# A change to a kernel

A Trainium2 kernel in Tile. Each change is traced through the code before it is run; then its result is given, and at the end why.

## The inputs

From the reference program:

~~~python
D_MODEL = 1024
BATCH = 1
SEQ = 128
DEPTH = 2
DEC_BATCH = 1
DEC_SEQ = 512
PAST_LEN = 128
GRID_W = 64
FNET_GROUPS = 4
FNET_GDIM = 64
FNET_WIDTH = FNET_GROUPS * FNET_GDIM
RET_HEADS = 6
RET_DK = 64
RET_DV = 64
HG_HEADS = 6
HG_DK = 64
HG_DV = 64
RET_WIDTH = RET_HEADS * RET_DV
HG_WIDTH = HG_HEADS * HG_DV
MIX_WIDTH = FNET_WIDTH + RET_WIDTH + HG_WIDTH
IN_SIZES = (FNET_WIDTH,
            RET_HEADS * RET_DK, RET_HEADS * RET_DK, RET_WIDTH, RET_WIDTH,
            HG_HEADS * HG_DK, HG_HEADS * HG_DK, HG_HEADS * HG_DK, HG_WIDTH, HG_WIDTH)
IN_WIDTH = sum(IN_SIZES)
D_FF = -(-(8 * D_MODEL) // (3 * 256)) * 256
CHUNK = 64
ROPE_BASE = 10000.0
LN_EPS = 1e-5
N_MOD = 6
ALPHA = (2 * DEPTH) ** 0.25
BETA = (8 * DEPTH) ** -0.25
kernel_name = "hybrid_fnet_retnet_hgrn2_diffusion_step"
_drawn_inputs = setup_inputs
def setup_inputs(seed: int = 0) -> dict:
    key = jax.random.key(seed)
    ks = jax.random.split(key, 17)
    f32 = jnp.float32
    def nrm(k, shape, s):
        return s * jax.random.normal(k, shape, f32)
    base_decay = np.log(-np.log(1.0 - 2.0 ** (-5.0 - np.arange(RET_HEADS))))
    return {
        "x_prompt": nrm(ks[0], (BATCH, SEQ, D_MODEL), 1.0),
        "x_sample": nrm(ks[1], (DEC_BATCH, DEC_SEQ, D_MODEL), 1.0),
        "c": nrm(ks[2], (DEC_BATCH, D_MODEL), 1.0),
        "state_ret": nrm(ks[3], (DEC_BATCH, DEPTH, 2, RET_HEADS, RET_DK, RET_DV), 0.5),
        "state_hgrn": nrm(ks[4], (DEC_BATCH, DEPTH, 2, HG_HEADS, HG_DK, HG_DV), 0.5),
        "c_ctx": nrm(ks[5], (D_MODEL,), 1.0),
        "w_mod": nrm(ks[6], (DEPTH, D_MODEL, N_MOD * D_MODEL), 0.5 * D_MODEL ** -0.5),
        "b_mod": nrm(ks[7], (DEPTH, N_MOD * D_MODEL), 0.02),
        "w_in": nrm(ks[8], (DEPTH, D_MODEL, IN_WIDTH), D_MODEL ** -0.5),
        "w_out": nrm(ks[9], (DEPTH, MIX_WIDTH, D_MODEL), BETA * MIX_WIDTH ** -0.5),
        "ret_log_decay": jnp.asarray(base_decay, f32) + nrm(ks[10], (DEPTH, 2, RET_HEADS), 0.05),
        "hg_lower_bound": nrm(ks[11], (2, DEPTH, HG_HEADS * HG_DK), 1.0),
        "ln_g": 1.0 + nrm(ks[12], (DEPTH, 2, D_MODEL), 0.02),
        "ln_b": nrm(ks[13], (DEPTH, 2, D_MODEL), 0.02),
        "w_gate": nrm(ks[14], (DEPTH, D_MODEL, D_FF), D_MODEL ** -0.5),
        "w_up": nrm(ks[15], (DEPTH, D_MODEL, D_FF), D_MODEL ** -0.5),
        "w_down": nrm(ks[16], (DEPTH, D_FF, D_MODEL), BETA * D_FF ** -0.5),
    }
def setup_inputs(seed=0):
    import zlib
    import numpy as np
    out = dict(_drawn_inputs(seed))
    spreads = {}
    factors = {'state_ret': 7.103, 'state_hgrn': 169.257}
    for name, (base, spread) in spreads.items():
        noise = np.random.default_rng([zlib.crc32(name.encode()), seed]).standard_normal(out[name].shape)
        drawn = base * np.exp(spread * noise) if base else spread * noise
        out[name] = __import__('jax').numpy.asarray(drawn.astype(out[name].dtype))
    for name, factor in factors.items():
        out[name] = (out[name] * factor).astype(out[name].dtype)
    return out
~~~

## The kernel

This version passes the check below. Parts that the changes do not touch are left out, as marked.

~~~python
from collections import deque
from contextlib import ExitStack
import concourse.bass as bass
import concourse.tile as tile
from concourse import mybir
from concourse._compat import with_exitstack
F32 = mybir.dt.float32
F32R = mybir.dt.float32r
BF16 = mybir.dt.bfloat16
U8 = mybir.dt.uint8
AF = mybir.ActivationFunctionType
ALU = mybir.AluOpType
L = 2
D = 1024
T = 640
NK = 8
NFF = 22
GROUPS = (((0, 4), (4, 4), (8, 4), (12, 4), (16, 6)), ((0, 4), (4, 4), (8, 4), (12, 4), (16, 6)))
ALPHA = float((2 * L) ** 0.25)
EPS = 1e-5
P = dict(pf=(0,), hf=0, hf4=2, vr0=1.0, vr=3.0, ew=5, lm=0, beg=12.0, dve=7.9, pace0=2.8, pace1=2.4, pace2=3.0, r=6.5, b=6.5, lev=2.4, v=6.1, hn=2.9, mixm=6.0, co=3.5, rco=4.0, rcs=3.0, norm=3.0)
HALVES = ((0, 256), (256, 384))
HH = (slice(0, 512), slice(512, 1024))
SWAP16 = [i ^ 16 for i in range(32)]
def pick(t2, p0, p1, off, dims):
    b = t2[p0:p1, 0:1]
    return bass.AP(b.tensor, b.offset + off, [list(list(b.ap)[0])] + [list(d) for d in dims])
class Slots:
    def __init__(self):
        self.rings, self.idle, self.held, self.size, self.n = {}, {}, {}, {}, 0
    def add(self, pool, kind, size, n, own=False):
        for i in range(n):
            self.rings[self.n] = (pool.ring(size, name=f"{kind}_{i}"), own)
            self.idle.setdefault(kind, deque()).append((self.n, self.n))
            self.n += 1
        self.size[kind] = size // 4
    def drop(self, *kinds):
        for kind in kinds:
            self.idle[kind] = deque(e for e in self.idle[kind] if not self.rings[e[1]][1])
    def lasting(self, kind):
        return [e for e in self.idle[kind] if not self.rings[e[1]][1]]
    def move(self, kind, to):
        e = self.lasting(kind)[0]
        self.idle[kind].remove(e)
        self.idle.setdefault(to, deque()).append(e)
        self.size[to] = self.size[kind]
    def view(self, kind, i, name, shape, dt):
        t = self.rings[i][0].tile([128, self.size[kind]], dt, name=name)
        n = 1
        for d in shape[1:]:
            n *= d
        v = t[:, 0:n]
        if len(shape) > 2:
            ax = "abcd"[:len(shape) - 1]
            v = v.rearrange(f"p ({' '.join(ax)}) -> p {' '.join(ax)}", **dict(zip(ax, shape[1:])))
        self.held[id(v)] = (kind, i, v)
        return v
    def get(self, kind, name, shape, dt=F32):
        assert self.idle[kind], f"no {kind} for {name}: {[n for n in self.names(kind)]}"
        return self.view(kind, self.idle[kind].popleft()[1], name, shape, dt)
    def names(self, kind):
        return [str(v.tensor.name) for k, i, v in self.held.values() if k == kind]
    def again(self, t, name, shape, dt=F32):
        kind, i, _ = self.held.pop(id(t))
        return self.view(kind, i, name, shape, dt)
    def rot(self, kind, name, shape, dt=F32):
        i = self.idle[kind].popleft()[1]
        self.idle[kind].append((self.n, i))
        v = self.view(kind, i, name, shape, dt)
        del self.held[id(v)]
        return v
    def free(self, *tiles):
        for t in tiles:
            kind, i, _ = self.held.pop(id(t))
            self.n += 1
            self.idle[kind].append((self.n, i))
    def oldest(self, kinds):
        return min((k for k in kinds if self.idle.get(k)), key=lambda k: self.idle[k][0])
    def can(self, **need):
        return all(sum(len(self.idle.get(c, ())) for c in (("wh", "vh") if k == "W" else (k,))) >= (n() if callable(n) else n)
                   for k, n in need.items())
class Order:
    def __init__(self):
        self.now = 0.0
        self.threads = []
    def pe(self, us):
        self.now += us
    def start(self, gen):
        self.threads.append([gen, 0.0, None])
# ... lines 90 to 103 left out
    def due(self, most=6):
        while most > 0 and self.step():
            most -= 1
    def finish(self):
        while self.threads:
            if not self.step():
                t = [th[1] for th in self.threads if th[1] > self.now]
                assert t, "threads wait for each other"
                self.now = min(t)
class Kernel:
    def __init__(self, ctx, tc, a, outs):
        self.tc, self.nc, self.a, self.outs = tc, tc.nc, a, outs
        nc = tc.nc
        PS = bass.MemoryType.PSUM
        self.const = ctx.enter_context(tc.tile_pool(name="const", bufs=1))
        self.wp = ctx.enter_context(tc.tile_pool(name="wp", bufs=1))
        self.actp = ctx.enter_context(tc.tile_pool(name="actp", bufs=1))
        self.psp = ctx.enter_context(tc.tile_pool(name="psp", bufs=8, space=PS))
        dram = ctx.enter_context(tc.tile_pool(name="dram", bufs=1, space=bass.MemoryType.DRAM))
# ... lines 123 to 129 left out
        self.xd = dram.tile([T, D], F32, name="xd")
        self.gd = dram.tile([L, 2, 2, D], F32, name="gd")
        c = self.const
        def load(name, shape, eng=nc.gpsimd):
            t = c.tile(list(shape), F32, name=name)
            eng.dma_start(t, a[name])
            return t
# ... lines 137 to 139 left out
        self.bonesr = c.tile([128, 128], F32R, name="bonesr")
# ... lines 141 to 145 left out
        self.mhalf = c.tile([128, 1], F32, name="mhalf")
        nc.vector.memset(self.mhalf, -0.5)
        self.epsc = c.tile([128, 1], F32, name="epsc")
        nc.vector.memset(self.epsc, EPS)
        self.jb = c.tile([128, 512], BF16, name="jb")
        self.modV = c.tile([128, L, 6, 2, NK], F32, name="modV")
        self.vT = c.tile([128, 32], F32, name="vT")
    def ps(self, name):
        return self.psp.tile([128, 512], F32, tag="ps", name=name, bufs=8)
    def ax(self, name, dt=F32R):
        return self.get("ax", name, (128, T), dt)
    def hts(self, name):
        return [self.actp.tile([128, NK, T], F32R, tag=f"hT{i}", name=f"{name}{i}", bufs=1) for i in range(2)]
    def split(self, raw, hi, lo, eng=None):
        self.nc.scalar.copy(hi, raw)
        (eng or self.nc.vector).tensor_tensor(lo, raw, hi.bitcast(F32), ALU.subtract)
    def loadw(self, src, kind=None, eng=None):
        kind = kind or self.mem.oldest(("wh", "vh"))[0]
        raw = self.mem.rot("wr", "wraw", (128, 1024))
        self.nc.sync.dma_start(raw, src)
        hi, lo = self.get(kind + "h", "whi", (128, 1024), F32R), self.get(kind + "l", "wlo", (128, 1024), F32R)
        self.split(raw, hi, lo, eng)
        return hi, lo
    def mm3(self, out, lh, ll, rh, rl, first, last):
        mm = self.nc.tensor.matmul
        mm(out, lh, rh, start=first, stop=False)
        mm(out, lh, rl, start=False, stop=False)
        mm(out, ll, rh, start=False, stop=last)
    def fm_half(self, w, hT, h, name):
        ps = self.ps(name)
        c0, n = HALVES[h]
        for k in range(NK):
            ks = slice(k * 128, (k + 1) * 128)
            self.mm3(ps[:, :n], w[0][:, ks], w[1][:, ks], hT[0][:, k, c0:c0 + n], hT[1][:, k, c0:c0 + n],
                     k == 0, k == NK - 1)
        return ps
    def silu_c(self, rp):
        nc = self.nc
        cvec = self.cvec
        cs = rp.tile([128, NK, 32], F32, name="cs")
        nc.vector.memset(cs, 0.0)
        csg = rp.tile([128, NK, 2], F32, name="csg")
        nc.scalar.activation(out=csg, in_=cvec, func=AF.Sigmoid)
        nc.vector.tensor_tensor(cs[:, :, 0:2], csg, cvec, ALU.mult)
        return cs
    def modulation0_k(self, ps, cs, wm, k):
        for j in range(4):
            c0 = 512 * (k % 2) + 128 * j
            self.nc.tensor.matmul(ps[32 * j:32 * j + 32, 0:128], cs[:, k, :], wm[:, c0:c0 + 128],
                                  start=(k == 0), stop=(k == NK - 1), tile_position=(0, 32 * j))
    def modulation0_rows(self, rp, ps):
        rows = rp.tile([128, 128], F32, tag="mrows", name="mrows", bufs=2)
        self.nc.vector.tensor_copy(rows, ps[:, 0:128])
        return rows
    def modulation0(self, rows, q):
        nc = self.nc
        pt = self.ps("modpt")
        nc.tensor.transpose(pt[:, 0:128], rows, self.ident)
        ks = slice(2 * q, 2 * q + 2)
        for w in range(2):
            src = pt[:, 0:128].rearrange("p (w b s) -> p w s b", w=2, b=2)[:, w, 0:2, :]
            nc.vector.tensor_tensor(self.modV[:, 0, w, :, ks], src,
                                    self.bmf[:, 0, w, ks].unsqueeze(1).to_broadcast([128, 2, 2]), ALU.add)
        v = self.modV[:, 0, 1, :, ks]
        nc.vector.tensor_scalar(v, v, 1.0, None, ALU.add)
    def modulation(self, l, which, pace, dve):
# ... lines 212 to 217 left out
        acc = self.const.tile([128, 6, 2, 2, NK], F32, name="acc", tag="acc", bufs=1)
        ahead, tails = deque(), deque()
        def load(h, n, k):
            wt = again(wts.popleft(), "wm", (128, 512))
            wts.append(wt)
            r0 = (which[n] * NK + k) * 128
            keep(nc.sync.dma_start(wt, self.a["w_modT"][l, r0:r0 + 128, h * 512:(h + 1) * 512]))
            ahead.append((h, n, k, wt))
        def finish_tails(left):
            while len(tails) > left:
                t, d = tails.popleft()
                keep(nc.scalar.activation(out=t, in_=t, func=AF.Copy, accum_out=d))
        for h in range(2):
            for s in range(2):
                csb[s] = again(csb[s], "csb", (128, 512))
                nc.sync.dma_start(csb[s], self.a["crow"][s, h * 512:(h + 1) * 512].unsqueeze(0).to_broadcast([128, 512]))
                if dve:
                    j = again(wts.popleft(), "junk", (128, 512))
# ... lines 236 to 258 left out
        for n, w in enumerate(which):
            v = self.modV[:, l, w] if w not in (2, 5) else acc[:, n, 0]
            nc.vector.tensor_tensor(v, acc[:, n, 0], acc[:, n, 1], ALU.add)
            nc.vector.tensor_tensor(v, v, self.bmf[:, l, w].unsqueeze(1).to_broadcast([128, 2, NK]), ALU.add)
            if w in (1, 4):
                nc.vector.tensor_scalar(v, v, 1.0, None, ALU.add)
# ... lines 265 to 271 left out
    def ln_rs(self, sp, st):
        nc = self.nc
        ag = sp.tile([128, 2], F32, tag="bnag", name="bnag", bufs=2)
        nc.vector.bn_aggr(ag, st)
        ve = sp.tile([128, 1], F32, tag="bnve", name="bnve", bufs=2)
        nc.gpsimd.tensor_scalar(ve, ag[:, 1:2], EPS, None, ALU.add)
        rs = sp.tile([128, 1], F32, tag="bnrs", name="bnrs", bufs=2)
        nc.gpsimd.tensor_tensor(rs, ve, self.mhalf, ALU.pow)
        return ag, rs
    def ln_scale(self, sp, st):
        ag, rs = self.ln_rs(sp, st)
        nm = sp.tile([128, 1], F32, tag="bnnm", name="bnnm", bufs=2)
        self.nc.vector.tensor_scalar(nm, ag[:, 0:1], rs, -1.0, ALU.mult, ALU.mult)
        return rs, nm
    def stats(self, sp):
        return sp.tile([128, 2, 6], F32, tag="bnst", name="bnst", bufs=4)
    def norm(self, sp, x, st):
        nc = self.nc
        rs, nm = self.ln_scale(sp, st)
        xn = sp.tile([128, D], F32, tag="y", name="xn", bufs=2)
        for h in range(2):
            nc.scalar.activation(out=xn[:, HH[h]], in_=x[:, HH[h]], func=AF.Identity, scale=rs, bias=nm)
        return xn
    def norm_T(self, sp, l, which, t, xn, hT, fast, parts=((0, 4), (4, 4))):
        nc = self.nc
        s = 1 if t == 4 else 0
        for k0, n in parts:
            pt = self.ps("lnT")
            for kk in range(n):
                k = k0 + kk
                nc.tensor.transpose(pt[:, kk * 128:(kk + 1) * 128], xn[:, k * 128:(k + 1) * 128], self.ident)
            hf = sp.tile([128, n, 128], F32, tag="hf", name="hf", bufs=2)
            for kk in range(n):
# ... lines 305 to 311 left out
            hs = hT[0][:, k0:k0 + n, t * 128:(t + 1) * 128]
            nc.scalar.copy(hs, hf)
            (nc.vector if fast else nc.gpsimd).tensor_tensor(hT[1][:, k0:k0 + n, t * 128:(t + 1) * 128], hf,
                                                             hs.bitcast(F32), ALU.subtract)
    def unit(self, fn, needs=(), us=2.6, mem=None):
        self.units.append((fn, tuple(needs), us, mem or {}))
    def have(self, *keys):
        return all(self.at.get(k, 1e18) <= self.o.now for k in keys)
    def mark(self, key, us=0.0):
        self.at[key] = self.o.now + us
    def run_units(self, ahead=6):
        o = self.o
        while self.units:
            o.due()
            for i, (fn, needs, us, mem) in enumerate(self.units[:ahead]):
                if self.have(*needs) and self.can(**mem):
                    del self.units[i]
                    fn()
                    o.pe(us)
                    break
            else:
# ... lines 333 to 335 left out
    def tm_weights(self, l, g):
        return [self.loadw(self.a["w_tm"][l, g, j]) for j in range(2)]
    def tm_part(self, ps, t, ws, hT, half):
        for k in range(4 * half, 4 * half + 4):
            wh, wl = ws[half]
            ks = slice((k % 4) * 256, (k % 4 + 1) * 256)
            ts = slice(t * 128, (t + 1) * 128)
            self.mm3(ps[:, 0:256], hT[0][:, k, ts], hT[1][:, k, ts], wh[:, ks], wl[:, ks], k == 0, k == NK - 1)
    def tm_unit(self, l, g, t, ws, hT):
        ps = self.ps("tps")
        for half in range(2):
            self.tm_part(ps, t, ws, hT, half)
        if g == 3:
            self.mark(("V", l, g, t), P["v"])
            self.nc.scalar.copy(self.Us[:, t, :] if t < 4 else self.Up, ps[:, 0:256])
        else:
            self.tm_out(l, g, t, ps, 2)
    def tm_out(self, l, g, t, ps, n):
        self.mark(("V", l, g, t), P["v"])
        for j in range(n):
            i = 2 * g + j
            dst = (self.VH[i] if i < 3 else self.VR[i - 3])[:, t, :]
            (self.nc.scalar.copy if j % 2 else self.nc.vector.tensor_copy)(dst, ps[:, j * 128:(j + 1) * 128])
    def tm_part0(self, ps, t, w, hT, q):
        ts = slice(t * 128, (t + 1) * 128)
        for k in (2 * q, 2 * q + 1):
            ks = slice((k % 2) * 512, (k % 2 + 1) * 512)
            self.mm3(ps, hT[0][:, k, ts], hT[1][:, k, ts], w[0][:, ks], w[1][:, ks], k == 0, k == NK - 1)
    def v_tiles(self, names):
        return [self.get("ax", n, (128, 5, 128)) for n in names]
    def tm_units(self, l, g, hT, needs=()):
        ws = {}
        def one(t):
            if g not in ws:
                ws[g] = self.tm_weights(l, g)
            self.tm_unit(l, g, t, ws[g], hT)
            if t == 4:
                for w in ws[g]:
                    self.free(*w)
        for t in range(5):
            self.unit(lambda t=t: one(t), [("hT", l, t)] + list(needs), 2.6, {"W": 2} if t == 0 else None)
    def mixers(self, l, hT, mp):
        nc, a, o = self.nc, self.a, self.o
        self.mp = mp
        wa = a["w_fm"][l]
        mem = self.mem
        mem.add(mp, "m4", 4096, 4, True)
        mem.add(mp, "m3", 3072, 6, True)
        mem.add(mp, "m2", 2048, 8, True)
        self.raws, self.mix = [None] * 6, [None] * NK
        mskf = self.m4("mskf", (128, 7, 128))
        nc.sync.dma_start(mskf, a["masks"])
        self.msk = mp.tile([128, 7, 128], U8, name="msk")
        nc.vector.tensor_copy(self.msk, mskf)
        self.free(mskf)
        self.forget_bounds(l)
        self.PF, self.PK = self.m3("PF", (128, 2, 3, 128)), self.m3("PK", (128, 2, 3, 128))
        self.Pq = self.m2("Pq", (128, 3, 128))
        self.Us, self.Up = self.m4("Us", (128, 4, 256)), self.m2("Up", (128, 256))
        self.hg = {}
        if l == 0:
            o.start(self.modulation(0, (2, 3, 4), P["pace0"], True))
        w = {}
        def half(i, h, name, us):
            if h == 0:
                w[i] = self.loadw(wa[i])
            ps = self.fm_half(w[i], hT, h, name)
            if h:
                self.free(*w[i])
            return ps
        hn = [[("hT", l, 0), ("hT", l, 1)], [("hT", l, 2), ("hT", l, 3), ("hT", l, 4)]]
        def b_unit(c, i, h):
            ps = half(3 * c + i, h, f"p{i}", 0)
            if i == 0 and h == 0:
                self.hg[c] = (self.m4("F", (128, 2, 512)), self.m4("K", (128, 2, 512)), self.m2("q"))
            F, K, q = self.hg[c]
            cols = slice(h * 256, (h + 1) * 256)
            if i < 2:
                parts = [(ps[:, 0:256], F[:, 1 - i, cols], K[:, i, cols])]
                if h:
                    parts.append((ps[:, 256:384], self.PF[:, 1 - i, c, :], self.PK[:, i, c, :]))
# ... lines 417 to 425 left out
            else:
                for src, d in [(ps[:, 0:256], q[:, cols])] + ([(ps[:, 256:384], self.Pq[:, c, :])] if h else []):
                    nc.scalar.activation(out=d, in_=src, func=AF.Sigmoid)
                    nc.vector.tensor_tensor(d, d, src, ALU.mult)
# ... lines 430 to 469 left out
        def add(fn, n, *args, needs=(), mem=({}, {})):
            def run(h):
                fn(*args, h)
                self.mark(("u", l, fn, *args, h))
            first = []
            if n > 1 and args != (0, 0):
                c, i = args
                first = [("u", l, fn, c, i - 1, 1) if i else ("u", l, fn, c - 1, n - 1, 1)]
            for h in range(2):
                self.unit(lambda h=h: run(h), hn[h] + list(needs) + (first if h == 0 else [("u", l, fn, *args, 0)]),
                          2.6 if h == 0 else 3.9, dict(mem[h], W=1) if h == 0 else mem[h])
# ... lines 481 to 493 left out
        def early_weights():
            for n, k in enumerate(self.korder):
                i = max(0, n - 2)
                yield lambda: ("u", l, e_unit, min(P["ew"] + i, 5), 0) in self.at and self.can(W=2 if n < 7 else 1)
                self.wo[k] = self.loadw(a["w_out"][l, k * 128:(k + 1) * 128, :])
        def more_room():
            yield lambda: self.have(("Hdone",), ("Rdone",), ("Fdone",))
            for _ in range(4):
                yield lambda: len(mem.lasting("m4")) >= 2
                mem.move("m4", "vh")
                mem.move("m4", "vl")
# ... lines 505 to 519 left out
    def m4(self, name, shape=(128, 1024), dt=F32):
        return self.get("m4", name, shape, dt)
    def m3(self, name, shape=(128, 768), dt=F32):
        return self.get("m3", name, shape, dt)
    def m2(self, name, shape=(128, 512), dt=F32):
        return self.get("m2", name, shape, dt)
    def forget_bounds(self, l):
        nc, mp, hlb = self.nc, self.mp, self.hlb
        if l == 0:
            return
        mxv = mp.tile([128, 2, 3], F32, name="mxv")
        nc.vector.tensor_tensor(mxv, hlb[:, :, 0, :], hlb[:, :, 1, :], ALU.max)
        ex = mp.tile([128, 2, 2, 3], F32, name="ex")
        for d in range(2):
            nc.vector.tensor_tensor(ex[:, :, d, :], hlb[:, :, d, :], mxv, ALU.subtract)
        nc.scalar.activation(out=ex, in_=ex, func=AF.Exp)
        sm = mp.tile([128, 2, 3], F32, name="sm")
        nc.vector.tensor_tensor(sm, ex[:, :, 0, :], ex[:, :, 1, :], ALU.add)
        nc.vector.reciprocal(sm, sm)
        for d in range(2):
            nc.vector.tensor_tensor(ex[:, :, d, :], ex[:, :, d, :], sm, ALU.mult)
        self.lb = mp.tile([128, 2, 3], F32, name="lbv")
        nc.vector.tensor_tensor(self.lb, ex[:, :, 0, :], ex[:, :, 1, :], ALU.add)
        nc.vector.tensor_tensor(self.lb, self.lb, ex[:, :, 0, :], ALU.subtract)
        self.om = mp.tile([128, 2, 3], F32, name="om")
        nc.vector.tensor_scalar(self.om, self.lb, -1.0, 1.0, ALU.mult, ALU.add)
    def decays(self, l):
        nc, mp, a = self.nc, self.mp, self.a
        rt = self.m2("rt", (128, 4, 128))
        nc.sync.dma_start(rt, a["rtab"])
        ct_ = mp.tile([128, 2], F32, name="ctab")
# ... lines 551 to 553 left out
        ea = mp.tile([128, 2, 6], F32, name="ea")
        nc.scalar.activation(out=ea, in_=self.lda[:, l], func=AF.Exp)
        nc.vector.tensor_scalar(ea, ea, -1.0, None, ALU.mult)
        ec = mp.tile([128, 3, 2], F32, name="ec")
        nc.scalar.activation(out=ec, in_=self.ldc[:, l], func=AF.Exp)
        nc.vector.tensor_scalar(ec, ec, -1.0, None, ALU.mult)
        self.gam = mp.tile([128, 3, 2], F32, name="gam")
        nc.scalar.activation(out=self.gam, in_=ec, func=AF.Exp, scale=128.0)
        self.zt = mp.tile([128, 2, 6], F32, name="zt")
# ... lines 563 to 569 left out
        DT = self.DT = self.m3("DT", (128, 6, 128))
# ... lines 571 to 573 left out
        nc.scalar.activation(out=DT, in_=DT, func=AF.Exp)
        nc.vector.tensor_tensor(DT, DT, self.ident.unsqueeze(1).to_broadcast([128, 6, 128]), ALU.add)
        self.free(rt)
    def cross_states(self, l, kind, ct, KT, Tsc, V, S):
        nc, a = self.nc, self.a
        pu = self.ps("U")[:, 0:384].rearrange("p (d n v) -> p d n v", d=2, n=3)
        for n in range(3):
            for d in range(2):
                tt, cc = (4, n) if ct is None else ((n if d == 0 else n + 1), ct)
                for hh in range(2):
                    hs = slice(64 * hh, 64 * hh + 64)
                    nc.tensor.matmul(pu[hs, d, n, :], KT[:, d, n, hs], V[cc][:, tt, hs], start=True, stop=True)
        self.o.pe(1.35)
        self.free(KT)
        if ct is None:
            fs = self.m2("fs", (128, 2, 3, 64))
            nc.scalar.copy(fs, pu)
            for hh in range(2):
                for d in range(2):
# ... lines 593 to 601 left out
    def new_states(self, l, kind, ct):
        S = self.m4("S", (128, 2, 4, 64))
        for hh in range(2):
            hs = slice(64 * hh, 64 * hh + 64)
            self.nc.sync.dma_start(S[hs, :, 0, :], self.a["s0"][l, kind, ct, hs, :, hs])
        if kind == 0:
            self.center(S[:, :, 0, :], S[:, :, 0, :], 2, 1)
        return S
    def cross_out(self, kind, ct, AT, S, Qd, V):
        nc = self.nc
        base = 3 if kind == 0 else 0
        po = self.ps("o")
        nu = 3 if ct is None else 4
        for u in range(nu):
            tt, cc = (4, u) if ct is None else (u, ct)
            out = po[:, u * 128:(u + 1) * 128]
            if ct is not None:
                for d in range(2):
                    for hh in range(2):
                        hs = slice(64 * hh, 64 * hh + 64)
                        nc.tensor.matmul(out[hs], S[hs, d, u if d == 0 else 3 - u, :], Qd[d][hs, u * 128:(u + 1) * 128],
                                         start=(d == 0), stop=False)
            for hh in range(2):
                v = V[cc][:, tt] if ct is not None or kind else self.prompt_v(cc)[:, 0]
                nc.tensor.matmul(out[64 * hh:64 * hh + 64], v[:, 64 * hh:64 * hh + 64], AT[:, hh, u, :],
                                 start=(ct is None), stop=True)
        self.o.pe(3.2 if ct is not None else 1.0)
        self.free(AT)
        if ct is None:
            for c in range(3):
                nc.scalar.copy(self.raws[base + c][:, 512:640], po[:, c * 128:(c + 1) * 128])
            self.free(*V)
        else:
            self.free(S)
            self.owed -= kind == 0
            self.raws[base + ct] = self.get("ax", "raw", (128, T))
            nc.scalar.copy(self.raws[base + ct][:, 0:512], po)
    def center(self, out, x, n, heads=2):
        nc = self.nc
        m = self.mp.tile([128, 8], F32, tag="cmean", name="cmean", bufs=1)[:, 0:n]
        xv, ov = (v.rearrange("p a (h v) -> p a h v", h=heads) for v in (x, out))
        m4 = m.rearrange("p (a h) -> p a h", h=heads)
        nc.vector.tensor_reduce(m4, xv, axis=mybir.AxisListType.X, op=ALU.add)
        nc.vector.scalar_tensor_tensor(ov, m4.unsqueeze(3).to_broadcast([128, n // heads, heads, 64]), -1.0 / 64, xv,
                                       ALU.mult, ALU.add)
    def hgrn(self, l, ct):
# ... lines 648 to 652 left out
        if ct is None:
            bases = (self.PF, self.PK, self.Pq)
            F, K = (t.rearrange("p d c w -> p d (c w)") for t in (self.PF, self.PK))
            q = self.Pq.rearrange("p c w -> p (c w)")
        else:
            bases = self.hg.pop(ct)
            F, K, q = bases
        nu = 3 if ct is None else 4
        W = nu * 128
        Qx = self.m4("Qx", (128, 2, W))
        ks = self.m2("ks", (128, W))
        nc.gpsimd.tensor_tensor(ks, K[:, 0, :], K[:, 1, :], ALU.add)
        nc.vector.tensor_tensor(Qx, F, q.unsqueeze(1).to_broadcast([128, 2, W]), ALU.mult)
        AT = self.m4("AT", (128, 2, nu, 128))
        Qf, Kf = Qx.rearrange("p d w -> p (d w)"), K.rearrange("p d w -> p (d w)")
        Tt, toff = F.rearrange("p d w -> p (d w)"), 0
        Tn, tnext = self.m4("Tm", (128, 2 * W)), 0
        Cs = deque(self.m2("C") for _ in range(2))
        def composite(lev):
            s = 1 << lev
            C = self.mem.again(Cs.popleft(), "C", (128, W))
            Cs.append(C)
            nc.scalar.copy(pick(C, 0, 128, 0, [[2 * s, W // s // 2], [s, 2], [1, s]]),
                           pick(Kf, 0, 128, 0, [[2 * s, W // s // 2], [W + s, 2], [1, s]]))
            return C
        C = composite(0)
        yield 2.0
        pd = [self.ps("pd") for _ in range(2)]
        for u in range(nu):
            for hh in range(2):
                pr, us = slice(64 * hh, 64 * hh + 64), slice(u * 128, (u + 1) * 128)
                nc.tensor.matmul(pd[hh][:, us], ks[pr, us], q[pr, us], start=True, stop=True)
        self.o.pe(0.44 * nu)
        self.free(ks, bases[2])
        for hh in range(2):
            nc.scalar.copy(AT[:, hh], pd[hh][:, 0:W].rearrange("p (u i) -> p u i", u=nu))
        yield 1.0
        S = None
        for lev in range(7):
            s = 1 << lev
            nb = W // s
            np_ = nb // 2
            pl = [self.ps("pl") for _ in range(2)]
            for u in range(nu):
                for hh in range(2):
                    p0 = 64 * hh
                    nc.tensor.matmul(pl[hh][:, u * 128:(u + 1) * 128], C[p0:p0 + 64, u * 128:(u + 1) * 128],
                                     pick(Qf, p0, p0 + 64, u * 128, [[2 * s, 64 // s], [W + s, 2], [1, s]]),
                                     start=True, stop=True)
            self.o.pe(0.44 * nu)
            for d in range(2):
                kv = pick(Kf, 0, 128, d * (W + s), [[2 * s, np_], [1, s]])
                tv = pick(Tt, 0, 128, toff + (nb + 1 if d == 0 else 0), [[2, np_], [0, s]])
                self.kv.tensor_tensor(kv, kv, tv, ALU.mult)
            if lev < 6:
                C = composite(lev + 1)
            self.kv.tensor_tensor(pick(Tn, 0, 128, tnext, [[np_, 2], [1, np_]]),
                                  pick(Tt, 0, 128, toff, [[nb, 2], [2, np_]]),
                                  pick(Tt, 0, 128, toff + 1, [[nb, 2], [2, np_]]), ALU.mult)
            qv = pick(Qf, 0, 128, 0, [[W + s, 2], [2 * s, np_], [1, s]])
            nc.vector.tensor_tensor(qv, qv, pick(Tt, 0, 128, toff + 1, [[nb - 1, 2], [2, np_], [0, s]]), ALU.mult)
            for hh in range(2):
                pv = pl[hh][:, 0:W].rearrange("p (u i) -> p u i", u=nu)
                if lev < 5:
                    nc.vector.copy_predicated(AT[:, hh], self.msk[:, lev, :].unsqueeze(1).to_broadcast([128, nu, 128]), pv)
                else:
                    for b in range(128 // s):
                        rows, cols = (slice(s * i, s * i + s) for i in (b, b ^ 1))
                        nc.scalar.copy(AT[rows, hh, :, cols], pv[rows, :, cols])
            Tt, toff, tnext = Tn, tnext, tnext + 2 * np_
            if lev == 0:
                self.free(bases[0])
            if lev == 5:
                self.free(*Cs)
            if lev == 4 and ct is not None:
                yield lambda: self.can(m4=1)
                S = self.new_states(l, 1, ct)
            if lev == 1:
                self.mark(("Hfree", ct))
            yield P["lev"]
        self.mark(("Hlast", ct))
        yield lambda: self.can(m3=1)
        pk = [self.ps("pk") for _ in range(2)]
        KT = self.m3("KT", (128, 2, 3, 128))
        for d in range(2):
            for n in range(3):
                u = n if ct is None or d == 0 else n + 1
                nc.tensor.transpose(pk[d][:, n * 128:(n + 1) * 128], K[:, d, u * 128:(u + 1) * 128], self.ident)
            nc.scalar.copy(KT[:, d], pk[d][:, 0:384].rearrange("p (n c) -> p n c", n=3))
        self.o.pe(0.7)
        self.free(bases[1])
        yield 1.6
        Tsc = lambda d, c: Tn[:, toff + (1 - d) * nu + c:toff + (1 - d) * nu + c + 1]
        yield lambda: self.have(*(("V", l, g, t) for g in (0, 1) for t in range(5)))
        self.cross_states(l, 1, ct, KT, Tsc, self.VH, S)
        self.free(Tn)
        yield P["co"]
        yield lambda: ct is None or self.can(ax=1)
        self.cross_out(1, ct, AT, S, (Qx[:, 1, :], Qx[:, 0, :]), self.VH)
        self.free(Qx)
        if ct is None:
            self.mark(("Hdone",), 0.0)
    def prompt_v(self, c):
        t, i = self.RP[c // 2], 3 + c % 2
        return t[:, i:i + 1, :]
    def retention(self, l, ct):
# ... lines 759 to 766 left out
        else:
            q, k = bases = (self.rqk.pop((ct, 0)), self.rqk.pop((ct, 1)))
        nu = 3 if ct is None else 4
        pl = [self.ps("pr") for _ in range(2)]
        for u in range(nu):
            for hh in range(2):
                pr, us = slice(64 * hh, 64 * hh + 64), slice(u * 128, (u + 1) * 128)
                nc.tensor.matmul(pl[hh][:, us], k[pr, us], q[pr, us], start=True, stop=True)
        pk = self.ps("pk")
        for u in range(nu):
            nc.tensor.transpose(pk[:, u * 128:(u + 1) * 128], k[:, u * 128:(u + 1) * 128], self.ident)
        self.o.pe(0.55 * nu)
        KT = self.m3("KT", (128, 2, 3, 128))
        pkv = pk.rearrange("p (u h k) -> p u h k", u=4, h=2)
        for d in range(2):
            kt = KT[:, d].rearrange("p u (h k) -> p u h k", h=2)
            if ct is None:
                z = self.zt[:, d, :].rearrange("p (c h) -> p c h", h=2).unsqueeze(3).to_broadcast([128, 3, 2, 64])
                nc.vector.tensor_tensor(kt, pkv[:, 0:3], z, ALU.mult)
            else:
# ... lines 787 to 790 left out
        AT = self.m4("AT", (128, 2, nu, 128))
        for hh in range(2):
            if ct is None:
                dv = self.DT.rearrange("p (c h) i -> p h c i", h=2)[:, hh]
            else:
                dv = self.DT[:, 2 * ct + hh, :].unsqueeze(1).to_broadcast([128, nu, 128])
            nc.vector.tensor_tensor(AT[:, hh], pl[hh][:, 0:nu * 128].rearrange("p (u i) -> p u i", u=nu), dv, ALU.mult)
        Qd = S = None
        if ct is not None:
            Qx = self.m4("Qr", (128, 2, 512))
            for d in range(2):
                nc.gpsimd.tensor_tensor(Qx[:, d, :].rearrange("p (u i) -> p u i", u=4),
                                        q.rearrange("p (u i) -> p u i", u=4),
                                        self.G[:, ct, d, :].unsqueeze(1).to_broadcast([128, 4, 128]), ALU.mult)
            Qd = (Qx[:, 0, :], Qx[:, 1, :])
            S = self.new_states(l, 0, ct)
            V = self.VR[ct]
# ... lines 808 to 814 left out
        yield lambda: ct is None or self.can(ax=1)
        self.cross_out(0, ct, AT, S, Qd, self.VR)
        self.mark(("Rlast", l, ct))
        if ct is None:
# ... lines 819 to 823 left out
    def head_norms(self, l, kind):
# ... lines 825 to 828 left out
        HV = ((0, 320), (320, 320))
# ... lines 830 to 839 left out
        for i in range(3):
            sq = sqs[i]
            for c0, n in HV:
                pv = self.ps("var")
                ins = [(self.bonesr, p[:, c0:c0 + n]) for p in parts[i]] if kind else [(self.bones, sq[:, c0:c0 + n])]
                for w, x in ins:
                    nc.tensor.matmul(pv[:, :n], w, x, start=x is ins[0][1], stop=x is ins[-1][1])
                nc.scalar.activation(out=sq[:, c0:c0 + n], in_=pv[:, :n], func=AF.Ln, bias=self.epsc)
            if kind:
                self.free(*parts[i])
# ... lines 850 to 857 left out
    def fourier(self, l):
        nc, a, mp = self.nc, self.a, self.mp
        yield lambda: self.have(*(("V", l, 3, t) for t in range(5))) and self.can(m4=3, m3=3, ax=2)
        U = self.Us
# ... lines 862 to 872 left out
        of = [self.ax(f"of{c}", F32) for c in range(2)]
        for par in range(2):
# ... lines 875 to 882 left out
            for c in range(2):
                ch = slice(c * 128, (c + 1) * 128)
                pf = self.ps("fp")
                for tt in range(2):
# ... lines 887 to 895 left out
                for cs in range(2):
                    cc = slice(cs * 256, (cs + 1) * 256)
                    self.mm3(po[:, 0:256], c64r[:, 0, cs, :], c64r[:, 1, cs, :], ph[:, cc], plo[:, cc], cs == 0, cs == 1)
                self.o.pe(0.7)
                nc.scalar.copy(of[c][:, 0:512].rearrange("p (k r) -> p r k", r=2)[:, par, :], po[:, 0:256])
                yield 0.5
            self.free(ph, plo)
        self.free(ue, c64r)
        for c in range(2):
            ch = slice(c * 128, (c + 1) * 128)
            pp = self.ps("fpp")
            nc.tensor.matmul(pp[:, 0:256], self.Up[:, ch], dp, start=True, stop=True)
            p2 = self.m2("p2", (128, 256))
            nc.scalar.copy(p2, pp[:, 0:256])
            yield 1.0
            po = self.ps("fo")
            for cs in range(2):
                nc.tensor.matmul(po[:, 0:128], c64[:, cs, :], p2[:, cs * 128:(cs + 1) * 128], start=(cs == 0), stop=(cs == 1))
            self.o.pe(0.9)
            nc.scalar.copy(of[c][:, 512:640], po[:, 0:128])
# ... lines 916 to 924 left out
    def feed(self, l, fp):
        nc, a, o = self.nc, self.a, self.o
        korder, wo = self.korder, self.wo
        xr = fp.tile([128, 5, D], F32, name="xr")
        for t in range(5):
            nc.sync.dma_start(xr[:, t, :], (a["x"] if l == 0 else self.xd)[t * 128:(t + 1) * 128, :])
        def pin(ins, late):
            if late:
                self.tc.keep_in_program_order(ins)
        def gates(g):
            r = []
            for s in range(2):
                gt = fp.tile([128, D], F32, tag="gate", name="gate", bufs=2)
                pin(nc.sync.dma_start(gt, self.gd[l, g, s, :].unsqueeze(0).to_broadcast([128, D])), g)
                r.append(gt)
            return r
        def lnpar(i):
            r = []
            for nm in ("ln_g", "ln_b"):
                v = fp.tile([128, D], F32, tag=nm, name=nm)
                pin(nc.sync.dma_start(v, a[nm][l, i, :].unsqueeze(0).to_broadcast([128, D])), i)
                r.append(v)
            return r
        def residual(t, h, ps, g, first, st=None):
            x, gt = xr[:, t, HH[h]], g[1 if t == 4 else 0]
            nc.vector.tensor_tensor(ps, ps, gt[:, HH[h]], ALU.mult)
            if first:
                nc.vector.scalar_tensor_tensor(x, x, ALPHA, ps, ALU.mult, ALU.add)
            else:
                nc.vector.tensor_tensor(x, x, ps, ALU.add)
            if st is not None:
                nc.vector.bn_stats(st[:, h, :], x)
        def post(t, x, st, par, key, which, hT, dst):
# ... lines 958 to 960 left out
            y = fp.tile([128, D], F32, tag="y", name="y", bufs=2)
            mu = fp.tile([128, 1], F32, tag="bnmu", name="bnmu", bufs=2)
# ... lines 963 to 979 left out
            def later():
                yield begin + P["beg"] - o.now
                for part in ((0, 4), (4, 4)):
                    with self.tc.high_priority(offset=2000):
                        self.norm_T(fp, key[1], which, t, xn, hT, fast, (part,))
                    o.pe(0.45)
                    if not fast and part[0] == 0:
                        yield 0.1
                self.mark(key, P["norm"])
# ... lines 989 to 1018 left out
        def later_modulation():
            yield lambda: ("gu", l, P["lm"]) in self.at
            if l == 0:
                yield from self.modulation(0, (5,), P["pace1"], False)
                yield from self.modulation(1, range(6), P["pace2"], False)
# ... lines 1024 to 1028 left out
        def gu_unit(f, h):
            if f not in wgu:
                wgu[f] = (self.loadw(a["w_gate"][l, f]), self.loadw(a["w_up"][l, f], eng=nc.gpsimd if f in P["pf"] else None))
                sgs[f] = fp.tile([128, T], F32, tag="sg", name="sg", bufs=1)
# ... lines 1033 to 1068 left out
        def last(t, x, st):
            if l < L - 1:
                post(t, x, st, par1, ("hT", l + 1, t), 0, hT, self.xd[t * 128:(t + 1) * 128, :])
            else:
                post(t, x, st, par1, None, 0, None,
                     self.outs["ys"][t * 128:(t + 1) * 128, :] if t < 4 else self.outs["yp"])
        def gu(f, h):
            self.unit(lambda: gu_unit(f, h), hn[h] + ([("gu", l, f)] if h else []), 5.2 if h == 0 else 7.8,
                      {"W": 2} if h == 0 else {"ax": 2})
# ... lines 1078 to 1095 left out
            def tm2(g, t):
                if g not in ws:
                    ws[g] = self.tm_weights(l + 1, g)
                    self.mark(("tm2", g))
                self.tm_unit(l + 1, g, t, ws[g], hT)
                left[g] -= 1
                if not left[g]:
                    for w in ws[g]:
                        self.free(*w)
# ... lines 1105 to 1115 left out
def trunk(ctx: ExitStack, tc: tile.TileContext, a, outs):
    ctx.enter_context(tc.manual_schedule(engines={mybir.EngineType.PE}))
    K = Kernel(ctx, tc, a, outs)
    nc = tc.nc
    K.o, K.units, K.at, K.dve, K.kv = Order(), [], {}, 0.0, nc.gpsimd
    hT = K.hts("hT")
    with tc.tile_pool(name="ini", bufs=1) as ip:
# ... lines 1123 to 1128 left out
        def load_x(*ts):
            for t in ts:
                xt = ip.tile([128, D], F32, tag="x0", name="x0", bufs=5)
                nc.sync.dma_start(xt, a["x"][t * 128:(t + 1) * 128, :])
                xts.append(xt)
        load_x(*range(5))
        for q in range(4):
            for kp in range(4):
# ... lines 1137 to 1139 left out
                else:
                    w = ip.tile([128, 1024], F32, tag="wm", name="wm", bufs=4)
# ... lines 1142 to 1151 left out
        pss, mps = [None] * 5, [None] * 4
        def weights(q, *ks):
            if mps[q] is None:
                mps[q] = K.ps("modps")
            for k in ks:
                K.modulation0_k(mps[q], cs, wms[4 * q + k // 2], k)
        def norm(t, q):
            K.norm_T(ip, 0, 0, t, xts[t], hT, t % 2 == 0, ((2 * q, 2),))
        def part(t, q):
            if q == 0:
                pss[t] = K.ps("tps")
            K.tm_part0(pss[t], t, ws[q], hT, q)
            if q == 3:
                K.tm_out(0, 0, t, pss[t], 4)
                K.mark(("V", 0, 1, t), P["v"])
# ... lines 1167 to 1189 left out
    for l in range(L):
        K.VR += K.v_tiles(("VR1", "VR2"))
        with tc.tile_pool(name=f"M{l}", bufs=1) as mp:
            K.mixers(l, hT, mp)
        with tc.tile_pool(name=f"F{l}", bufs=1) as fp:
            hT = K.feed(l, fp)
def _tables():
    import numpy as np
    f = np.float32
    def r12(v):
        v = np.ascontiguousarray(v, f)
        b = v.view(np.uint32)
        b = (b + np.uint32(0x7FF) + ((b >> np.uint32(12)) & np.uint32(1))) & np.uint32(0xFFFFF000)
        return b.view(f)
# ... lines 1204 to 1208 left out
    t["rtab"] = np.stack([np.maximum(rel, 0), np.maximum(-rel, 0), np.tile(i + 1, (128, 1)), np.tile(128 - i, (128, 1))],
# ... lines 1210 to 1212 left out
    for lev in range(7):
# ... lines 1214 to 1223 left out
    def two_parts(v):
        v = v.astype(f)
        h = r12(v)
        return np.stack([h, v - h])
# ... lines 1228 to 1245 left out
    def n(v):
        return np.asarray(v)
# ... lines 1248 to 1257 left out
    tiles = []
# ... lines 1259 to 1279 left out
        for hh in range(2):
# ... lines 1281 to 1283 left out
_OUTS = {"yp": (128, D), "ys": (512, D), "sr": (L, 2, 6, 64, 64), "sh": (L, 2, 6, 64, 64)}
def kernel(**inputs):
# ... lines 1286 to 1290 left out
    for k, v in _arrange(**inputs).items():
        arrays[f"in_{k}"] = v
        args[k] = nc.dram_tensor(f"in_{k}", v.shape, mybir.dt.from_np(v.dtype), kind="ExternalInput").ap()
    for k, s in _OUTS.items():
        outs[k] = nc.dram_tensor(f"out_{k}", s, F32, kind="ExternalOutput").ap()
# ... lines 1296 to 1301 left out
~~~

## The check

Each version is built for the chip and then run in the instruction-level simulator with its race detector on. The run must end, and the outputs must be finite and agree with the reference within bounds. A version can fail by a data race, a semaphore race, a deadlock, NaN or inf, wrong values, a read of memory that it has not written, or a refusal by the build. The simulator fills memory that was never written with NaN and refuses most reads of bytes that still belong to an earlier tile. Tile gives a tile its slot at its first write; tiles of one tag take their slots in the order in which the code first writes them, while other ready work may be reordered; a deadlock over slots is found when the kernel is built.

## Change 1, to the kernel above

~~~diff
--- before.py
+++ after.py
@@ -385,8 +385,9 @@
         self.raws, self.mix = [None] * 6, [None] * NK
         mskf = self.m4("mskf", (128, 7, 128))
         nc.sync.dma_start(mskf, a["masks"])
-        self.msk = mp.tile([128, 7, 128], U8, name="msk")
-        nc.vector.tensor_copy(self.msk, mskf)
+        self.msk = mp.tile([128, 5, 64], U8, name="msk")
+        for b in (slice(0, 64), slice(64, 128)):
+            nc.vector.tensor_copy(self.msk[b], mskf[b, 0:5, b])
         self.free(mskf)
         self.forget_bounds(l)
         self.PF, self.PK = self.m3("PF", (128, 2, 3, 128)), self.m3("PK", (128, 2, 3, 128))
@@ -677,28 +678,35 @@
             return C
         C = composite(0)
         yield 2.0
-        pd = [self.ps("pd") for _ in range(2)]
-        for u in range(nu):
-            for hh in range(2):
-                pr, us = slice(64 * hh, 64 * hh + 64), slice(u * 128, (u + 1) * 128)
-                nc.tensor.matmul(pd[hh][:, us], ks[pr, us], q[pr, us], start=True, stop=True)
+        A = AT.rearrange("p h u i -> p (h u) i")
+        def halves(name):
+            return [self.ps(name)[:, 0:W // 2].rearrange("p (u i) -> p u i", u=nu) for _ in range(2)]
+        def blocks():
+            for u in range(nu):
+                for hh in range(2):
+                    for b in range(2):
+                        t0 = u * 128 + 64 * b
+                        yield slice(64 * hh, 64 * hh + 64), slice(64 * b, 64 * b + 64), hh, u, b, t0
+        pd = halves("pd")
+        for pr, rows, hh, u, b, t0 in blocks():
+            nc.tensor.matmul(pd[hh][rows, u], ks[pr, t0:t0 + 64], q[pr, t0:t0 + 64], start=True, stop=True)
         self.o.pe(0.44 * nu)
         self.free(ks, bases[2])
         for hh in range(2):
-            nc.scalar.copy(AT[:, hh], pd[hh][:, 0:W].rearrange("p (u i) -> p u i", u=nu))
+            nc.scalar.copy(AT[:, hh, :, 0:64], pd[hh])
         yield 1.0
         S = None
         for lev in range(7):
             s = 1 << lev
             nb = W // s
             np_ = nb // 2
-            pl = [self.ps("pl") for _ in range(2)]
-            for u in range(nu):
-                for hh in range(2):
-                    p0 = 64 * hh
-                    nc.tensor.matmul(pl[hh][:, u * 128:(u + 1) * 128], C[p0:p0 + 64, u * 128:(u + 1) * 128],
-                                     pick(Qf, p0, p0 + 64, u * 128, [[2 * s, 64 // s], [W + s, 2], [1, s]]),
-                                     start=True, stop=True)
+            pl = halves("pl")
+            for pr, rows, hh, u, b, t0 in blocks():
+                if lev < 6:
+                    qs = pick(Qf, pr.start, pr.stop, t0, [[2 * s, 32 // s], [W + s, 2], [1, s]])
+                else:
+                    qs = Qf[pr, (1 - b) * W + t0 + 64 - 128 * b:(1 - b) * W + t0 + 128 - 128 * b]
+                nc.tensor.matmul(pl[hh][rows, u], C[pr, t0:t0 + 64], qs, start=True, stop=True)
             self.o.pe(0.44 * nu)
             for d in range(2):
                 kv = pick(Kf, 0, 128, d * (W + s), [[2 * s, np_], [1, s]])
@@ -711,14 +719,20 @@
                                   pick(Tt, 0, 128, toff + 1, [[nb, 2], [2, np_]]), ALU.mult)
             qv = pick(Qf, 0, 128, 0, [[W + s, 2], [2 * s, np_], [1, s]])
             nc.vector.tensor_tensor(qv, qv, pick(Tt, 0, 128, toff + 1, [[nb - 1, 2], [2, np_], [0, s]]), ALU.mult)
+            if lev == 6:
+                nc.scalar.copy(A[64:128, :, 64:128], A[64:128, :, 0:64])
             for hh in range(2):
-                pv = pl[hh][:, 0:W].rearrange("p (u i) -> p u i", u=nu)
                 if lev < 5:
-                    nc.vector.copy_predicated(AT[:, hh], self.msk[:, lev, :].unsqueeze(1).to_broadcast([128, nu, 128]), pv)
+                    nc.vector.copy_predicated(AT[:, hh, :, 0:64], self.msk[:, lev, :].unsqueeze(1).to_broadcast([128, nu, 64]),
+                                              pl[hh])
+                elif lev == 5:
+                    for b in range(4):
+                        rows, cols = slice(32 * b, 32 * b + 32), slice(32 - 32 * (b % 2), 64 - 32 * (b % 2))
+                        nc.scalar.copy(AT[rows, hh, :, cols], pl[hh][rows, :, cols])
                 else:
-                    for b in range(128 // s):
-                        rows, cols = (slice(s * i, s * i + s) for i in (b, b ^ 1))
-                        nc.scalar.copy(AT[rows, hh, :, cols], pv[rows, :, cols])
+                    for b in range(2):
+                        rows = slice(64 * b, 64 * b + 64)
+                        nc.scalar.copy(AT[rows, hh, :, 64 - 64 * b:128 - 64 * b], pl[hh][rows])
             Tt, toff, tnext = Tn, tnext, tnext + 2 * np_
             if lev == 0:
                 self.free(bases[0])
~~~

### Trace

1. The diff, hunk by hunk.
 - `mixers`: `self.msk` shrinks from [128,7,128] to [128,5,64] U8, filled by two vector copies, one per 64-partition half.
 - `hgrn`, first products: a merged view `A` of `AT`, helpers `halves` and `blocks`, and `pd` cut to [128,nu,64] per bank. Each 128x128 matmul becomes two 64x64 matmuls.
 - The copy into `AT` fills only columns 0:64.
 - Level loop: `pl` has the same half layout, with a separate moving operand at level 6.
 - Evacuation: at level 6 a scalar move of rows 64:128 from columns 0:64 to 64:128. Masked copies are 64 wide, and the level 5 and 6 block copies are rewritten.
 - No pool tag, slot count, yield or `o.pe` charge changes.

2. Mask. `self.msk[b]` is [64,5,64], and `mskf[b, 0:5, b]` takes the same partitions, levels 0 to 4 and the 64 columns of the same block. `mskf` has 7*128 = 896 columns in a 1024-column slot. Both copies start at the same partition on each side (0, then 64), fp32 to U8 in SBUF. The only printed reader is under `lev < 5`, so levels 5 and 6 are not missed. The two copies cover all 128 partitions before `self.free(mskf)`. A pair of levels s = 1..16 lies within 32 tokens, hence inside one 64 block, so no mask bit is lost.

3. `blocks` by hand, with nu = 4.
 - First trip: u=0, hh=0, b=0, t0=0, pr 0:64, rows 0:64.
 - Second trip: b=1, t0=64, rows 64:128.
 - A middle trip: u=2, hh=1, b=0, t0=256, pr 64:128, rows 0:64.
 - Last trip: u=3, hh=1, b=1, t0=448, ending at 512 = W.
 With nu = 3 the last t0 is 320, ending at 384 = W. `halves` gives W//2 = 256 columns as 4x64, or 192 as 3x64, inside one 512-column bank.

4. Are the small matmuls legal? K = 64 at partition 0 or 64, M = 64 and output partition 0 or 64. The Trainium skill says the row tile follows the operands' start partition and the column tile the output's, at multiples of 32. Positions (0,0), (0,64), (64,0) and (64,64) fit. `cross_out` already runs fp32 64x64 work on the diagonal tiles, and `pd` already started its operands at row 64. The off-diagonal pairs are new, but they combine the same two rules. Output is 64 fp32 columns.

5. Can two row tiles write one PSUM bank at once? The Trainium skill warns that different row tiles must not hit the same bank, while different column tiles may. Here the row tile is 64*hh and the bank is `pd[hh]` or `pl[hh]`, a separate tile of the 8-bank ring. Each bank therefore sees one row tile only, with two column tiles. That closes the collision question between TensorE writes.

6. Does `start=True` destroy an earlier product? It clears bits over the bank and the quadrants written, not data. Every product here is a single matmul that overwrites its own 64 columns and 64 partitions, and nothing accumulates. M = 64 fills two whole quadrants, so no inactive partitions are left. Both b values write each u, so `pd[hh]` and `pl[hh]` are entirely written before they are read.

7. Moving operand, levels 0 to 5. For s=1 the dims are [2,32],[W+1,2],[1,1]: position 2m comes from direction 0 at t0+2m, position 2m+1 from direction 1 at t0+2m+1. That is the old selection restricted to one block. For s=8 the counts are 4*2*8 = 64. For s=32 they are 1*2*32 = 64, with the second run at W+t0+32. The partition dim is untouched, and the access stays inside Qf.

8. Moving operand, level 6. For b=0, t0=128u, the slice is W+128u+64 to W+128u+128: direction 1, second query block. For b=1, t0=128u+64, it is 128u to 128u+64: direction 0, first block. The old pattern took columns 0:64 from direction 0 and 64:128 from direction 1, so the operand agrees. With u=3, b=0 the end is 512+512 = 1024, the row length of Qf.

9. Does each product land in the right place? Up to level 5, `AT[row, hh, u, 0:64]` holds the row's own block of queries.
 - `pd` fills 64 columns on both halves; the masked copies use [128,nu,64] for out, mask and data, with only the data in PSUM.
 - Level 5: b=0 gives rows 0:32, columns 32:64; b=1 gives rows 32:64, columns 0:32; b=2 gives 64:96 with 32:64; b=3 gives 96:128 with 0:32. That matches `b ^ 1` inside each block.
 - Level 6: `A[64:128, :, 64:128]` takes the second block's diagonal to its final columns. Then b=0 writes rows 0:64, columns 64:128, and b=1 writes rows 64:128, columns 0:64. All four quadrants of `AT` are filled for both hh.

10. Could the b=1 write overtake the move's read, or the move read stale bytes? The move and later copies are all on ScalarE in program order, on the same tile, and the move is emitted before the `hh` loop. Its earlier writers are the scalar `pd` copies, the vector masked copies and the scalar level 5 copies, also emitted before it. Tile tracks read-after-write and write-after-read on tile accesses and adds the waits. `A` is a view of `AT`'s tensor, so its accesses belong to the same tile. Source and destination columns are disjoint.

11. Are unwritten bytes read? Columns 64:128 of `AT` are empty until level 6. Up to then only columns 0:64 are accessed, and the move reads only those. `cross_out` reads `AT[:, hh, u, :]` after the loop, when both halves are written.

12. Slots and names. `self.free(*Cs)` at level 5 precedes the level 6 read of `C`. Is that newly dangerous? The yields, `get`/`free` calls and `o.pe` charges are unchanged, so the slot hand-out order is identical, and the number of PSUM tiles per level stays two. The removed names `pv`, `us` and `p0` have no later printed reader in `hgrn`. The merge `(h u)` is over contiguous dims. The `b` in `mixers` is a plain local. `free(AT)` still receives the original view.

13. WAR on Qf: the `qv` update follows the matmuls in program order, now over more readers on the one in-order TensorE queue; Tile tracks them. Level 6's plain slice is the same tensor.

14. Some lines of `hgrn`, `mixers` and `_tables` are left out; none is needed for the index work above. No fault was found. The riskiest new access is the move of the second diagonal block, closed by its place before both b=1 writes and the waits that Tile adds. The off-diagonal 64x64 tiles come next, closed by one bank per row tile. The forecast is a pass.

Verdict before the run: it passes the check (chance of passing: 86 in 100).

### Result

The version passed the check. It also gave the right result on a Trainium2 chip.

## Why change 1 passed

A near version failed with a data race:

~~~text
PsumBankConflict: PSUM bank conflict (core 0): PE WRITE(pd_1079) and the earlier PE WRITE(pd_1079) both use PSUM bank 4, partitions 0-31, and nothing orders them: the earlier instruction is PE instruction #485 and engine PE is only synchronized with PE instructions through #412. PSUM collision: two Tensor Engine matmuls from different row tiles (stationary operands at SBUF partitions 0 and 64, tiling mode 64x64) write the same PSUM bank quadrant (partitions 0-63 and 0-63) without ordering. The PE array runs different row tiles of one tiling mode concurrently; on trn2 this is NRT error 1004 (PSUM_COLLISION) at 4 or more fp32 columns per matmul and silently wrong sums at 1-2 columns.
[cut]
~~~

From that version to this one (the hunks that bear on the fault; one other is left out):

~~~diff
--- before.py
+++ after.py
@@ -680,6 +680,6 @@
         yield 2.0
         A = AT.rearrange("p h u i -> p (h u) i")
-        def halves(ps):
-            return ps[:, 0:W].rearrange("p (g i) -> p g i", i=64)
+        def halves(name):
+            return [self.ps(name)[:, 0:W // 2].rearrange("p (u i) -> p u i", u=nu) for _ in range(2)]
         def blocks():
             for u in range(nu):
@@ -687,11 +687,12 @@
                     for b in range(2):
                         t0 = u * 128 + 64 * b
-                        yield slice(64 * hh, 64 * hh + 64), slice(64 * b, 64 * b + 64), hh * nu + u, b, t0
-        pd = self.ps("pd")
-        for pr, rows, g, b, t0 in blocks():
-            nc.tensor.matmul(halves(pd)[rows, g], ks[pr, t0:t0 + 64], q[pr, t0:t0 + 64], start=True, stop=True)
+                        yield slice(64 * hh, 64 * hh + 64), slice(64 * b, 64 * b + 64), hh, u, b, t0
+        pd = halves("pd")
+        for pr, rows, hh, u, b, t0 in blocks():
+            nc.tensor.matmul(pd[hh][rows, u], ks[pr, t0:t0 + 64], q[pr, t0:t0 + 64], start=True, stop=True)
         self.o.pe(0.44 * nu)
         self.free(ks, bases[2])
-        nc.scalar.copy(A[:, :, 0:64], halves(pd))
+        for hh in range(2):
+            nc.scalar.copy(AT[:, hh, :, 0:64], pd[hh])
         yield 1.0
         S = None
@@ -700,11 +701,11 @@
             nb = W // s
             np_ = nb // 2
-            pl = self.ps("pl")
-            for pr, rows, g, b, t0 in blocks():
+            pl = halves("pl")
+            for pr, rows, hh, u, b, t0 in blocks():
                 if lev < 6:
                     qs = pick(Qf, pr.start, pr.stop, t0, [[2 * s, 32 // s], [W + s, 2], [1, s]])
                 else:
                     qs = Qf[pr, (1 - b) * W + t0 + 64 - 128 * b:(1 - b) * W + t0 + 128 - 128 * b]
-                nc.tensor.matmul(halves(pl)[rows, g], C[pr, t0:t0 + 64], qs, start=True, stop=True)
+                nc.tensor.matmul(pl[hh][rows, u], C[pr, t0:t0 + 64], qs, start=True, stop=True)
             self.o.pe(0.44 * nu)
             for d in range(2):
~~~

The place most easily broken is the PSUM target of the new 64x64 products. `blocks()` alternates `hh`, so stationary operands start at partition 0 or 64, which are two row tiles, while `b` puts outputs at rows 0:64 and 64:128. The Trainium skill states that different row tiles may not access one PSUM bank at the same time, while different column tiles may, in disjoint partitions. The line that respects this is `return [self.ps(name)[:, 0:W // 2]... for _ in range(2)]` with the write to `pd[hh][rows, u]`: each bank sees one row tile, and two live tiles never share a bank.

The near version took one tile, `pd = self.ps("pd")`, and separated the heads only by column group, `hh * nu + u`. Its message names two PE writes to `pd_1079` in bank 4, from stationary operands at partitions 0 and 64, both covering partitions 0-63, with nothing ordering them. Likely the pair is `hh=0, b=0` and `hh=1, b=0`; their columns are disjoint, but the rule is by bank and quadrant. The same single-tile form stood in `pl`.

The trace in hindsight. The forecast was right, and step 5 decided it: "Each bank therefore sees one row tile only, with two column tiles." The near version's message confirms that this was the risk.

Recounting step 3 gives a last `t0` of 448 for `nu = 4` and 320 for `nu = 3`. In step 8, `b=0` at `u=3` ends at 1024, and `b=1` starts at 128u. Both agree with the code.

Step 14 ranked the move of the second diagonal block as riskiest and the off-diagonal tiles next; the near run points to the latter. The pass in the simulator and on the chip settles the doubts of steps 4, 9 and 10 about tile positions, placement and the move's order. Step 14 notes that lines of `hgrn`, `mixers` and `_tables` are left out.

To carry over. When matmuls are cut into smaller array tiles, list for each PSUM tile the start partitions of the stationary operands that write it and the quadrants they write: different row tiles of one tiling mode that write the same quadrant without ordering need different banks, even when their columns are disjoint.
